# A change to a kernel

A Trainium2 kernel in raw Bass. Each change is traced through the code before it is run; then its result is given, and at the end why.

## The inputs

From the reference program:

~~~python
D_MODEL = 2048
BATCH = 1
SEQ = 512
DEPTH = 1
CHUNK = 64
N_PREV_CHUNKS = 8
BAND = (N_PREV_CHUNKS + 1) * CHUNK
ATTN_HEADS = 8
ATTN_HEAD_DIM = 128
ATTN_WIDTH = ATTN_HEADS * ATTN_HEAD_DIM
REL_CLIP = 128
SSM_WIDTH = D_MODEL // 2
SSM_GROUP = 16
SSM_GROUPS = SSM_WIDTH // SSM_GROUP
SSM_STATE = 64
DT_MIN = 0.001
DT_MAX = 0.1
IN_SPLITS = (ATTN_WIDTH, 2 * ATTN_WIDTH, 3 * ATTN_WIDTH, 3 * ATTN_WIDTH + SSM_WIDTH,
             3 * ATTN_WIDTH + SSM_WIDTH + D_MODEL)
IN_WIDTH = 3 * ATTN_WIDTH + SSM_WIDTH + 2 * D_MODEL
PEER_HEADS = 8
PEER_NKEYS = 128
PEER_EXPERTS = PEER_NKEYS * PEER_NKEYS
PEER_HALF = 128
PEER_QDIM = 2 * PEER_HALF
PEER_TOPK = 16
PEER_BLOCK = 128
PLE_DIM = 256
LN_EPS = 1e-5
kernel_name = "hybrid_chunk_attn_s5_peer_deepnorm"
~~~

The reference program's inputs, by name, type and shape:

~~~text
x: float32 [1, 512, 2048]
p: float32 [1, 1, 512, 256]
ln_in_g: float32 [2048]
ln_in_b: float32 [2048]
w_in: float32 [1, 2048, 8192]
attn_rel_bias: float32 [1, 8, 257]
ssm_lam_re: float32 [1, 64, 64]
ssm_lam_im: float32 [1, 64, 64]
ssm_log_dt: float32 [1, 64]
ssm_b_re: float32 [1, 64, 64, 16]
ssm_b_im: float32 [1, 64, 64, 16]
ssm_c_re: float32 [1, 64, 16, 64]
ssm_c_im: float32 [1, 64, 16, 64]
ssm_d: float32 [1, 64, 16]
w_ssm_glu: float32 [1, 1024, 1024]
w_attn_up: float32 [1, 1024, 2048]
w_ssm_up: float32 [1, 1024, 2048]
w_mix_out: float32 [1, 2048, 2048]
ln1_g: float32 [1, 2048]
ln1_b: float32 [1, 2048]
w_peer_q: float32 [1, 2048, 2048]
peer_sub_keys: float32 [1, 8, 2, 128, 128]
peer_u: float32 [1, 16384, 2048]
peer_v: float32 [1, 16384, 2048]
ple_w_in: float32 [1, 256, 2048]
ple_norm_g: float32 [1, 2048]
ple_w_gate: float32 [1, 2048, 2048]
ln2_g: float32 [1, 2048]
ln2_b: float32 [1, 2048]
~~~

## The kernel

This version passes the check below. Parts that the changes do not touch are left out, as marked.

~~~python
import concourse.bass as bass
import numpy as np
from concourse import mybir
F32 = mybir.dt.float32
F32R = mybir.dt.float32r
U32 = mybir.dt.uint32
ALU = mybir.AluOpType
ACT = mybir.ActivationFunctionType
AX = mybir.AxisListType
P = 128
S = 512
D = 2048
TT = S // P
# ... lines 14 to 20 left out
CB_G = 8
CB_Q = CB_G // 2
QN = GROUPS // 2
RH, NK, TOPK = 8, 128, 16
EB = NK
# ... lines 26 to 34 stand in the diff
SL = 2048
HALF = SL // 2
N_IN = 64
N_GLU = 4
N_UP = 16
N_OUT, N_Q, N_GATE = 16, 16, 16
N_U, N_V = 128, 128
AT_GLU = N_IN
AT_UP = AT_GLU + N_GLU
AT_OUT = AT_UP + N_UP
AT_Q = AT_OUT + N_OUT
AT_GATE = AT_Q + N_Q
AT_U = AT_GATE + N_GATE
AT_V = AT_U + N_U
N_SLABS = AT_V + N_V
# ... lines 50 to 73 left out
        last = eng.scalar_tensor_tensor(o_im, ta, -1.0, tb, ALU.mult, ALU.subtract)
    else:
        last = eng.tensor_tensor(o_im, ta, tb, ALU.add)
    eng.drain()
    return last
def build_trunk(nc, x, p_t, vecs, weights, band_ext, lam_re, lam_im, log_dt, b_in, c_in, d_skip,
                keys_t, ple_w, out):
    kb = 1024
    base = 1152
    ring_at, a_at = base, base + 48 * kb
    c_at = a_at + 64 * kb
    k_at = c_at + 32 * kb
    w_at = k_at + 2 * kb
    def sb(name, shape, at, dt=F32):
        return nc.alloc_sbuf_tensor_at(name, shape, dt, offset=int(at))
    def w(name, shape, at_kb, dt=F32):
        return sb(name, shape, w_at + at_kb * kb, dt)
    raw = [sb(f"raw{i}", [P, SL], ring_at + 8 * kb * i) for i in range(2)]
    whi = [sb(f"whi{i}", [P, SL], ring_at + 16 * kb + 8 * kb * i, F32R) for i in range(2)]
    wlo = [sb(f"wlo{i}", [P, SL], ring_at + 32 * kb + 8 * kb * i, F32R) for i in range(2)]
    h0_hi = sb("h0_hi", [P, DC, S], a_at, F32R)
    h0_lo = sb("h0_lo", [P, DC, S], a_at + 32 * kb, F32R)
    xt = sb("xt", [P, TT, D], c_at)
    y_attn = sb("y_attn", [P, WC, S], c_at)
    y_ssm = sb("y_ssm", [P, WC, S], c_at + 16 * kb)
    ident = sb("ident", [P, P], k_at)
    iota = sb("iota", [P, P], k_at + 512)
    stat = sb("stat", [P, TT, 4, 6], k_at + 1024)
# ... lines 102 to 107 stand in the diff
    row_sum = sb("row_sum", [P, TT], k_at + 1600)
    row_rec = sb("row_rec", [P, TT], k_at + 1632)
    g_in = w("g_in", [P, D], 0)
    b_ln_in = w("b_ln_in", [P, D], 8)
    q_h = w("q_h", [P, S], 0)
# ... lines 113 to 150 left out
    res = sb("res", [P, TT, D], a_at)
# ... lines 152 to 170 left out
    mt = [w(f"mt{i}", [P, S], 70 + 2 * i) for i in range(2)]
# ... lines 172 to 187 left out
    keys = sb("keys", [P, 2 * RH, NK], c_at + 8 * kb)
    v_all = sb("v_all", [P, TT, 2 * RH, TOPK], c_at + 16 * kb)
    i_all = sb("i_all", [P, TT, 2 * RH, TOPK], c_at + 20 * kb)
    rest = sb("rest", [P, TT, NK], c_at + 24 * kb)
    sel_i = sb("sel_i", [P, TT, P], c_at + 26 * kb)
    sel_j = sb("sel_j", [P, TT, P], c_at + 28 * kb)
    sel_g = sb("sel_g", [P, TT, P], c_at + 30 * kb)
    cand = sb("cand", [P, TT, TOPK, TOPK], c_at)
# ... lines 196 to 211 stand in the diff
    ps_p, ps_s, ps_t, ps_x, ps_y = ps[0:2], ps[2:4], ps[4:6], ps[6], ps[7]
    ps_pt = [ps_t[0], ps_t[1], ps_s[0], ps_s[1]]
    def hot_in(m):
        return ps[2 + m][:, :].rearrange("p (t z b i) -> p z b t i", t=2, z=2, i=4)
    def hot_out(s, m):
        at = HOT * (s % 2) + 2 * m
        return gate_st[s // 2][:, :, at:at + 2, :]
    def dram(name, shape):
        return nc.dram_tensor(name, shape, F32, kind="Internal").ap()
    h0_d = dram("h0_d", [TT, P, D])
# ... lines 222 to 229 stand in the diff
    def sm(name):
        sem[name] = nc.alloc_semaphore(name)
        return sem[name]
    raw_landed = [sm("raw_landed0"), sm("raw_landed1")]
    hi_made, lo_made, blk_done, evac = sm("hi_made"), sm("lo_made"), sm("blk_done"), sm("evac")
    x_landed = [sm(f"x_landed{i}") for i in range(TT)]
    ln_in_landed, ident_made = sm("ln_in_landed"), sm("ident_made")
    var_ready, std_ready, rstd_ready = sm("var_ready"), sm("std_ready"), sm("rstd_ready")
    xn_ready, h_ready, turned = sm("xn_ready"), sm("h_ready"), sm("turned")
# ... lines 239 to 256 left out
    mt_turned, mt_used = sm("mt_turned"), sm("mt_used")
    ple_landed, ln1_landed, pw_done, pw_evac = sm("ple_landed"), sm("ln1_landed"), sm("pw_done"), sm("pw_evac")
    keys_landed, emb_g_landed = sm("keys_landed"), sm("emb_g_landed")
    sq_made, ms_ready, rms_ready = sm("sq_made"), sm("ms_ready"), sm("rms_ready")
    picks_made, exps_made, gates_made, picks_turned = sm("picks_made"), sm("exps_made"), sm("gates_made"), sm("picks_turned")
    pick_gh_made = sm("pick_gh_made")
    hot_made, hot_done, hot_moved, hot_evac = sm("hot_made"), sm("hot_done"), sm("hot_moved"), sm("hot_evac")
    pick_stored = [sm("pick_stored0"), sm("pick_stored1")]
    act_stored = [sm("act_stored0"), sm("act_stored1")]
    aux_landed = [sm("aux_landed0"), sm("aux_landed1")]
# ... lines 267 to 272 stand in the diff
        if first == 0:
            engine.wait_ge(h_ready, t + 1)
        elif t in POOL_TILES[first]:
            engine.wait_ge(pool_h_ready, pool_count(first) + POOL_TILES[first].index(t) + 1)
        else:
            others = [u for u in range(TT) if u not in POOL_TILES[first]]
            engine.wait_ge(h_ready, TT * first - pool_count(first) + others.index(t) + 1)
    block = nc.Block()
    with block:
        @block.sync
        def _(sp):
            def load_slab(n, slot):
                sp.wait_ge(lo_made, 2 * n + 1)
                sp.dma_start(raw[slot][:, :], weights[bass.ds(n, 1), :, :].rearrange("a p n -> (a p) n")
                             ).then_inc(raw_landed[slot], 16)
# ... lines 288 to 307 left out
            with sp.Fori(0, HEADS) as i:
# ... lines 309 to 311 left out
                for b in range(8):
                    load_slab(8 * i + b + 2, b % 2)
                    if b == 1:
                        sp.wait_ge(max_made, TT * i + 1)
                        bias = band_d[bass.ds(i, 1)].rearrange("a p n -> (a p) n")
                        sp.dma_start(band[:, 0:192], bias[:, 0:192]).then_inc(band_landed, 16)
                        sp.dma_start(band[64:P, 192:256], bias[64:P, 192:256]).then_inc(band_landed, 16)
# ... lines 319 to 335 left out
            def row(j):
# ... lines 337 to 347 left out
            sp.dma_start(ln_g[:, :], row(2)).then_inc(ln1_landed, 16)
            sp.dma_start(ln_b[:, :], row(3)).then_inc(ln1_landed, 16)
# ... lines 350 to 357 left out
            sp.dma_start(emb_g[:, :], row(4)).then_inc(emb_g_landed, 16)
            sp.dma_start(keys[:, :, :], keys_t).then_inc(keys_landed, 16)
            slabs_then = (AT_U + 4 * (HOT_FROM + HOT_ITER + 3)) // 2
            with sp.Fori(AT_Q // 2 + 1, slabs_then) as j:
                for s in range(2):
                    load_slab(2 * j + s, s)
            def load_aux(sbn, k):
                sp.dma_start(act_in[k][:, :, :], act_d[bass.ds(sbn, 1)].rearrange("a p b t -> (a p) b t")
                             ).then_inc(aux_landed[k], 16)
                sp.dma_start(gate_in[k][:, :, :].rearrange("p t i -> p (t i)"),
# ... lines 368 to 374 stand in the diff
                    load_slab(2 * j + s, s)
            def expert_pair(j, last):
                for k in range(2):
                    n = AT_V + 8 * j + 4 * k
                    load_slab(n + 2, 0)
                    load_slab(n + 3, 1)
# ... lines 381 to 388 stand in the diff
            with sp.Fori(0, SB // 2 - 1) as j:
                expert_pair(j, False)
# ... lines 391 to 397 stand in the diff
            sp.wait_ge(h0_stored, 16 * TT)
        @block.gpsimd
        def _(pool):
# ... lines 401 to 411 stand in the diff
                                     (pick_stored[0], 16),
                                     (pick_stored[1], 16)):
                pool.sem_inc(counter, credits)
            def scalar_then(out_, a, scalar, b, op0, op1):
# ... lines 416 to 433 left out
            pool.tensor_tensor(R("den"), R("u"), R("w"), ALU.add).then_inc(den_ready, 1)
# ... lines 435 to 497 left out
            def low_part(j, slot):
                for half in range(2):
                    part = slice(half * HALF, (half + 1) * HALF)
                    pool.wait_ge(hi_made, 4 * j + 2 * slot + half + 1)
                    pool.tensor_tensor(wlo[slot][:, part], raw[slot][:, part],
                                       whi[slot][:, part].bitcast(F32), ALU.subtract).then_inc(lo_made, 1)
# ... lines 504 to 515 left out
            def low_parts(first, end):
                with pool.Fori(first, end) as j:
                    for slot in range(2):
                        low_part(j, slot)
            def biases(b, first):
                for n, t in enumerate(POOL_TILES[first]):
                    pool.wait_ge(gained, pool_count(first) + n + 1)
                    pool.tensor_tensor(res[:, t, :], res[:, t, :], b[:, :], ALU.add).then_inc(pool_h_ready, 1)
# ... lines 524 to 540 stand in the diff
                act.activation(std[:, :], std[:, :], ACT.Sqrt).then_inc(std_ready, TT)
            def turned_hi(dst, first):
                for t in range(TT):
                    for g in range(4):
                        act.wait_ge(turned, 16 * first + 4 * t + g + 1)
                        act.activation(dst[:, 4 * g:4 * g + 4, t * P:(t + 1) * P],
                                       ps[4 * (t % 2) + g][:, :].rearrange("p (c t) -> p c t", c=4),
                                       copy).then_inc(turn_hi, 1)
# ... lines 549 to 557 left out
            act.wait_ge(raw_landed[0], 16)
            for half in range(2):
                part = slice(half * HALF, (half + 1) * HALF)
                act.activation(whi[0][:, part], raw[0][:, part], copy).then_inc(hi_made, 1)
# ... lines 562 to 565 left out
            with act.Fori(0, HEADS) as i:
                def split_next(b):
                    nxt = b + 1
                    slot = nxt % 2
                    act.wait_ge(raw_landed[slot], 16 * (4 * i + nxt // 2 + 1))
                    act.wait_ge(blk_done, 8 * i + b + 1)
                    for half in range(2):
                        cols = slice(half * HALF, (half + 1) * HALF)
                        act.activation(whi[slot][:, cols], raw[slot][:, cols], copy).then_inc(hi_made, 1)
                def wait_block(b):
                    act.wait_ge(blk_done, 8 * i + b + 2)
# ... lines 577 to 601 left out
                act.activation(q_h[:, :], ps_p[1][:, :], copy).then_inc(qkv_made, 1)
# ... lines 603 to 608 left out
                act.activation(k_h[:, :], ps_p[0][:, :], copy).then_inc(qkv_made, 1)
# ... lines 610 to 614 left out
                act.activation(h_st[:, :, :, 1:], ps_s[0][:, :].rearrange("p (r q n) -> p r q n", r=2, q=CB_Q),
                               copy).then_inc(h_filled, 1)
                step(3)
                act.activation(v_h[:, :], ps_p[1][:, :], copy).then_inc(qkv_made, 1)
# ... lines 619 to 626 left out
                act.activation(v_keys[:, :, :], ps_t[0][:, :].rearrange("p (k n) -> p k n", k=TT),
                               copy).then_inc(v_made, 1)
# ... lines 629 to 634 left out
                for t in range(TT):
                    act.wait_ge(pt_done, TT * i + t + 1)
                    act.activation(prob_t[:, 0:t + 1, t * P:(t + 1) * P],
                                   ps_pt[t][:, 0:(t + 1) * P].rearrange("p (k n) -> p k n", n=P),
                                   copy).then_inc(pt_made, 1)
# ... lines 640 to 645 left out
                act.activation(y_attn[:, bass.ds(i, 1), :], ps_y[:, :].unsqueeze(1), copy).then_inc(branch_made, 1)
# ... lines 647 to 649 left out
            for hi, y in ((ys_hi, y_ssm), (ya_hi, y_attn)):
                for c in range(0, WC, 2):
                    act.activation(hi[:, c:c + 2, :], y[:, c:c + 2, :], copy).then_inc(split_hi_made, 1)
            def next_hi(at, j, s, used_sem, used):
                slot = (s + 1) % 2
                act.wait_ge(raw_landed[slot], 16 * (at // 2 + j + 1 + s))
                act.wait_ge(used_sem, used)
                for half in range(2):
                    part = slice(half * HALF, (half + 1) * HALF)
                    act.activation(whi[slot][:, part], raw[slot][:, part], copy).then_inc(hi_made, 1)
            with act.Fori(0, N_GLU // 2) as j:
                for s in range(2):
# ... lines 662 to 664 left out
                    for half in range(2):
                        act.wait_ge(blk_done, BLK_GLU + m + half + 1)
                        act.activation(glu_s[half][:, :], ps_p[half][:, :], ACT.Sigmoid).then_inc(evac, 1)
# ... lines 668 to 685 left out
            act.wait_ge(blk_done, BLK_OUT)
            act.wait_ge(h0_stored, 16 * TT)
            for t in range(TT):
                act.dma_start(res[:, t, :], h0_d[t]).then_inc(res_landed, 16)
            def projections(at, blk0, o0, func, start=0, end=DC // 2, more=None):
                with act.Fori(start, end) as j:
                    for s in range(2):
                        o = 2 * j + s
                        next_hi(at, j, s, blk_done, blk0 + o)
                        act.wait_ge(blk_done, blk0 + o + 1)
                        act.wait_ge(mt_turned, o0 + o + 1)
                        act.activation(mt[s][:, :], ps_p[s][:, :], func).then_inc(evac, 1)
# ... lines 698 to 700 left out
            def embedding_out(q):
                t, c = q // 4, q % 4
                act.wait_ge(pw_done, q + 1)
                act.activation(emb[:, t, c * 512:(c + 1) * 512], ps[2 + q % 2][:, :], copy).then_inc(pw_evac, 1)
# ... lines 705 to 714 left out
            def squares(o):
                act.drain()
                act.activation(junk[:, :], emb[:, :, :].rearrange("p t d -> p (t d)")[:, bass.ds(o * 1024, 1024)],
                               ACT.Square, accum_out=sq_sum[:, bass.ds(o, 1)]).then_inc(sq_made, 1)
# ... lines 719 to 723 left out
            def store_picks(it, h):
                act.wait_ge(hot_evac, 2 * it + h + 1)
                act.dma_start(pick_d[:, :, bass.ds(64 * (2 * it + h), 64)].rearrange("b p n -> p b n"),
                              gate_st[h][:, :, :, :].rearrange("p b t i -> p b (t i)")
                              ).then_inc(pick_stored[h], 16)
            def experts(j, hots, stores=False):
                for s in range(4):
                    e = 4 * j + s
                    slot = (s + 1) % 2
                    act.wait_ge(raw_landed[slot], 16 * (AT_U // 2 + 2 * j + (s + 1) // 2 + 1))
                    act.wait_ge(blk_done, BLK_U + e)
                    for half in range(2):
                        part = slice(half * HALF, (half + 1) * HALF)
                        act.activation(whi[slot][:, part], raw[slot][:, part], copy).then_inc(hi_made, 1)
                    if s == 0 and stores:
                        store_picks(j - HOT_FROM - 1, 1)
                    if s == 2 and hots:
                        store_picks(j - HOT_FROM, 0)
# ... lines 742 to 752 stand in the diff
                            act.wait_ge(pick_stored[h], 16 * (it + 1))
                        act.wait_ge(hot_done, 4 * it + s + 1)
                        for m in range(HOT // 2):
                            last = act.activation(hot_out(s, m), hot_in(m)[:, 0], copy)
                        last.then_inc(hot_moved, 1)
            with act.Fori(0, HOT_FROM - 1) as j:
                experts(j, False)
            act.wait_ge(picks_made, 1)
            act.activation(sel_g[:, :, :], sel_g[:, :, :], ACT.Exp).then_inc(exps_made, 1)
# ... lines 762 to 770 stand in the diff
                experts(j, True, True)
            with act.Fori(HOT_FROM + HOT_ITER, HOT_FROM + HOT_ITER + 1) as j:
                experts(j, False, True)
            with act.Fori(HOT_FROM + HOT_ITER + 1, SB) as j:
                experts(j, False)
            def expert_pair(j, last):
                for q in range(8):
                    if last and q == 7:
# ... lines 779 to 794 stand in the diff
                for half in range(2):
                    pe.wait_ge(lo_made, 2 * n + half + 4)
                    for c in range(8 * half, 8 * half + 8):
                        cols = slice(c * P, (c + 1) * P)
                        if chunk_ready is not None:
                            chunk_ready(c)
                        pe.matmul(bank[:, :], whi[slot][:, cols], rhs_hi[:, c, :], start=c == 0, stop=False)
# ... lines 802 to 804 left out
                last.then_inc(blk_done, 1)
# ... lines 806 to 901 left out
            def two_blocks(n, slot, blk, rhs, pieces=False):
                for half in range(2):
                    pe.wait_ge(lo_made, 2 * n + half + 4)
                    pe.wait_ge(evac, blk - BLK_GLU + half + 1)
# ... lines 906 to 908 left out
                    for c in range(WC):
                        if pieces and c % 2 == 0:
                            pe.wait_ge(split_lo_made, c // 2 + 1)
                        part = slice(half * HALF + c * P, half * HALF + (c + 1) * P)
# ... lines 913 to 916 left out
                    last.then_inc(blk_done, 1)
# ... lines 918 to 924 left out
            def projections(at, blk0, o0, rhs_hi, rhs_lo, second, chunk_ready=None):
                def first(o, s, ready=None):
                    pe.wait_ge(evac, blk0 + o - BLK_GLU + 1)
                    block_of(ps_p[s], s, at + o, rhs_hi, rhs_lo, ready)
                def then(o, s):
                    pe.wait_ge(evac, blk0 + o - BLK_GLU + 3)
                    pe.wait_ge(mt_used, o0 + o + 1)
                    second(o, s).then_inc(mt_turned, 1)
# ... lines 933 to 965 left out
            def experts(j, hots):
                for s in range(4):
                    e = 4 * j + s
                    pe.wait_ge(evac, BLK_U + e - BLK_GLU + 1)
                    block_of(ps_p[s % 2], s % 2, AT_U + e, h1_hi, h1_lo)
                    if hots:
                        pe.wait_ge(hot_made, e - 4 * HOT_FROM + 1)
                        for k in range(HOT):
                            last = pe.matmul(ps[2 + k // 2][:, (k % 2) * 2 * P:(k % 2 + 1) * 2 * P],
                                             hot_j[:, k, :], hot_g[:, k, :, :].rearrange("p z i -> p (z i)"),
                                             start=True, stop=True)
                        last.then_inc(hot_done, 1)
            with pe.Fori(0, HOT_FROM) as j:
# ... lines 979 to 985 stand in the diff
                experts(j, True)
            with pe.Fori(HOT_FROM + HOT_ITER, SB) as j:
# ... lines 988 to 1003 stand in the diff
                                rows = slice(t * P, (t + 1) * P)
                                part = slice(b * 512, (b + 1) * 512)
                                pe.matmul(bank[:, :], ew_hi[k][:, b, rows], whi[slot][:, part], start=b == 0,
                                          stop=False)
                                pe.matmul(bank[:, :], ew_hi[k][:, b, rows], wlo[slot][:, part], start=False,
                                          stop=False)
                                last = pe.matmul(bank[:, :], ew_lo[k][:, b, rows], whi[slot][:, part],
                                                 start=False, stop=b == 3)
                            last.then_inc(v_done, 1)
        @block.vector
        def _(dve):
            def tt(o, a, b, op):
                return dve.tensor_tensor(o, a, b, op)
            def quarter(tiles, t, c):
                dve.bn_stats(stat[:, t, c, :], tiles[:, t, c * 512:(c + 1) * 512])
            def variance(t):
# ... lines 1020 to 1033 stand in the diff
            def bias(tiles, b, t):
                dve.drain()
                tt(tiles[:, t, :], tiles[:, t, :], b[:, :], ALU.add).then_inc(h_ready, 1)
            def normalised(tiles, g, b, first):
                for t in range(TT):
                    variance(t)
# ... lines 1040 to 1045 left out
            def turned_lo(dst_lo, dst_hi, first):
                for t in range(TT):
                    for g in range(4):
                        dve.wait_ge(turn_hi, 16 * first + 4 * t + g + 1)
                        tt(dst_lo[:, 4 * g:4 * g + 4, t * P:(t + 1) * P],
                           ps[4 * (t % 2) + g][:, :].rearrange("p (c t) -> p c t", c=4),
                           dst_hi[:, 4 * g:4 * g + 4, t * P:(t + 1) * P].bitcast(F32),
                           ALU.subtract).then_inc(turn_lo, 1)
# ... lines 1054 to 1168 left out
            for n, (y, hi, lo) in enumerate(((y_ssm, ys_hi, ys_lo), (y_attn, ya_hi, ya_lo))):
                for c in range(0, WC, 2):
                    dve.wait_ge(split_hi_made, n * WC // 2 + c // 2 + 1)
                    tt(lo[:, c:c + 2, :], y[:, c:c + 2, :], hi[:, c:c + 2, :].bitcast(F32),
                       ALU.subtract).then_inc(split_lo_made, 1)
            def split(src, hi, lo):
                dve.tensor_copy(hi, src)
                dve.drain()
                return tt(lo, src, hi.bitcast(F32), ALU.subtract)
            with dve.Fori(0, WC // 2) as j:
                for s in range(2):
                    m = 2 * j + s
                    dve.wait_ge(evac, m + 3)
                    at = bass.ds(m, 1)
# ... lines 1183 to 1185 left out
                    split(y3, y2_hi[:, at, :], y2_lo[:, at, :]).then_inc(glu_made, 1)
                    dve.drain()
            with dve.Fori(0, DC // 2) as j:
                for s in range(2):
                    d = 2 * j + s
                    dve.wait_ge(sig_made, d + 1)
                    dve.wait_ge(blk_done, BLK_UP + 2 * d + 1)
                    tt(up_a[:, :], ps_p[0][:, :], gates[s][:, 0, :], ALU.mult).then_inc(evac, 1)
                    dve.wait_ge(blk_done, BLK_UP + 2 * d + 2)
                    tt(up_s[:, :], ps_p[1][:, :], gates[s][:, 1, :], ALU.mult).then_inc(evac, 1)
# ... lines 1196 to 1198 left out
                    at = bass.ds(d, 1)
                    split(up_m[:, :].unsqueeze(1), m_hi[:, at, :], m_lo[:, at, :]).then_inc(merged, 1)
                    dve.drain()
            dve.wait_ge(res_landed, 16 * TT)
            for c in range(4):
                with dve.Fori(2 * c, 2 * c + 2) as j:
                    for s in range(2):
                        o = 2 * j + s
                        dve.wait_ge(mt_turned, o + 3)
                        at = bass.ds(o * P, P)
                        dve.scalar_tensor_tensor(res[:, :, at], res[:, :, at], ALPHA,
                                                 ps_t[s][:, :].rearrange("p (t n) -> p t n", t=TT), ALU.mult,
                                                 ALU.add).then_inc(mt_used, 1)
# ... lines 1212 to 1235 left out
            def best_keys(first, end):
                with dve.Fori(first, end) as j:
                    for s in range(2):
                        o = 2 * j + s
                        dve.wait_ge(mt_turned, N_OUT + o + 3)
# ... lines 1241 to 1243 left out
                        at = bass.ds(o, 1)
# ... lines 1245 to 1251 left out
            dve.tensor_scalar(sq_tot[:, :], sq_tot[:, :], 1.0 / D, EPS, ALU.mult, ALU.add).then_inc(ms_ready, 1)
# ... lines 1253 to 1261 left out
            with dve.Fori(0, RH) as j:
                def embed(s):
                    o = 2 * j + s
                    dve.wait_ge(mt_turned, N_OUT + N_Q + o + 3)
                    at = bass.ds(o * P, P)
                    tt(emb_add[:, :, :], ps_t[s][:, :].rearrange("p (t n) -> p t n", t=TT), emb[:, :, at],
                       ALU.mult).then_inc(mt_used, 1)
# ... lines 1269 to 1285 left out
                at = bass.ds(j * TOPK, TOPK)
# ... lines 1287 to 1302 left out
                for eq, sel in ((eq_a, sel_i), (eq_b, sel_j)):
                    dve.tensor_reduce(sel[:, :, at], eq[:, :, :, :], AX.X, ALU.add)
                dve.drain()
            dve.sem_inc(picks_made, 1)
            dve.wait_ge(exps_made, 1)
            g4 = sel_g[:, :, :].rearrange("p t (r k) -> p (t r) k", k=TOPK)
            dve.tensor_reduce(gate_sum[:, :], g4, AX.X, ALU.add)
            dve.drain()
# ... lines 1311 to 1318 stand in the diff
                for z, src in enumerate((pick_i[:, at], pick_j[:, at], pick_gh[:, at].bitcast(F32), pick_gl[:, at])):
                    dve.tensor_copy(cols[:, z, :], src)
                dve.drain()
            def one_hots(s):
                group = slice(HOT * s, HOT * (s + 1))
                rows = iota[:, :].unsqueeze(1).to_broadcast([P, HOT, P])
# ... lines 1325 to 1347 left out
            columns(0)
            one_hots(0).then_inc(hot_made, 1)
            with dve.Fori(0, HOT_ITER - 1) as j:
                for s in range(4):
                    group_after(j, s)
# ... lines 1353 to 1396 stand in the diff
    order = [b for h in range(HEADS)
             for b in (24 + h, h, 8 + h, 16 + h, 32 + 4 * h, 33 + 4 * h, 34 + 4 * h, 35 + 4 * h)]
    parts = [_blocks(i["w_in"][0], DC)[order].reshape(N_IN, P, SL)]
    glu = _blocks(i["w_ssm_glu"][0], WC).reshape(N_GLU, 2, P, HALF).transpose(0, 2, 1, 3)
    parts.append(glu.reshape(N_GLU, P, SL))
# ... lines 1402 to 1440 left out
~~~

## The check

Each version is built for the chip and then run in the instruction-level simulator with its race detector on. The run must end, and the outputs must be finite and agree with the reference within bounds. A version can fail by a data race, a semaphore race, a deadlock, NaN or inf, wrong values, a read of memory that it has not written, or a refusal by the build. The simulator fills memory that was never written with NaN and refuses most reads of bytes that still belong to an earlier tile. The race detector takes semaphore waits and drains, with what follows from them, as order. Queue order serves between TensorE's matmuls and transposes, except in the row-tile case below; on another engine it does not order a compute instruction's write after an earlier compute instruction's read, whatever the distance. It also counts as data races, when nothing orders them, two engines on one PSUM bank and 32-partition quadrant, reads included; two matmuls from different row tiles of one tiling mode into one bank and quadrant; and two Pool instructions in which different Q7 cores both read or both write the same 16 partitions, the cores being counted from each operand's start partition. A wait on an engine's compute instruction covers its earlier compute instructions. Most reads of SBUF or PSUM bytes last written under another tensor's name are refused, padding included.

## Change 1, to the kernel above

~~~diff
--- before.py
+++ after.py
@@ -26,9 +26,14 @@
 SB = EB // 4
 HOT = 8
 HOT_FROM = 2
-HOT_ITER = S // (4 * HOT)
+TD = TT - 1
+SD = TD * P
+HOT_ITER = SD // (4 * HOT)
+PICKS = RH * TOPK
+ROWS = 4
 PLE = 256
-POOL_TILES = ((), (1, 2), (0, 1, 2))
+LN2_ORDER = (TD,) + tuple(range(TD))
+POOL_TILES = ((), (1, 2), LN2_ORDER[:-1])
 EPS = 1e-5
 ALPHA = 2.0 ** 0.25
 SCALE = DH ** -0.5
@@ -102,6 +107,7 @@
     mv = sb("mv", [P, TT, 2], k_at + 1408)
     std = sb("std", [P, TT], k_at + 1440)
     rstd = sb("rstd", [P, TT], k_at + 1472)
+    lane = sb("lane", [P, 1], k_at + 1664)
     shift = sb("shift", [P, TT], k_at + 1504)
     row_max = sb("row_max", [P, TT], k_at + 1536)
     neg_max = sb("neg_max", [P, TT], k_at + 1568)
@@ -196,16 +202,24 @@
     cand_rest = sb("cand_rest", [P, TT, TOPK * TOPK], c_at + 4 * kb)
     eq_a = sb("eq_a", [P, TT, TOPK, TOPK], c_at + 8 * kb)
     eq_b = sb("eq_b", [P, TT, TOPK, TOPK], c_at + 12 * kb)
-    pick_i = sb("pick_i", [P, S], c_at)
-    pick_j = sb("pick_j", [P, S], c_at + 2 * kb)
-    pick_gh = sb("pick_gh", [P, S], c_at + 4 * kb, F32R)
-    pick_gl = sb("pick_gl", [P, S], c_at + 6 * kb)
+    pick_i = sb("pick_i", [P, SD], c_at)
+    pick_j = sb("pick_j", [P, SD], c_at + 2 * kb)
+    pick_gh = sb("pick_gh", [P, SD], c_at + 4 * kb, F32R)
+    pick_gl = sb("pick_gl", [P, SD], c_at + 6 * kb)
     cols = sb("cols", [P, 4, 4 * HOT], c_at + 8 * kb)
-    act_in = [sb("act_in0", [P, 4, S], c_at), w("act_in1", [P, 4, S], 0)]
-    gate_in = [sb("gate_in0", [P, S, 4], c_at + 8 * kb), w("gate_in1", [P, S, 4], 8)]
-    ew_hi = [sb("ew_hi0", [P, 4, S], c_at + 16 * kb, F32R), w("ew_hi1", [P, 4, S], 16, F32R)]
-    ew_lo = [sb("ew_lo0", [P, 4, S], c_at + 24 * kb, F32R), w("ew_lo1", [P, 4, S], 24, F32R)]
-    ew = sb("ew", [P, 4, S], a_at + 56 * kb)
+    act_in = [sb("act_in0", [P, 4, SD], c_at), w("act_in1", [P, 4, SD], 0)]
+    gate_in = [sb("gate_in0", [P, SD, 4], c_at + 8 * kb), w("gate_in1", [P, SD, 4], 8)]
+    ew_hi = [sb("ew_hi0", [P, 4, SD], c_at + 16 * kb, F32R), w("ew_hi1", [P, 4, SD], 16, F32R)]
+    ew_lo = [sb("ew_lo0", [P, 4, SD], c_at + 24 * kb, F32R), w("ew_lo1", [P, 4, SD], 24, F32R)]
+    ew = w("ew", [P, 4, SD], 48)
+    row = [sb(f"row{i}", [P, D], a_at + (32 + 8 * i) * kb) for i in range(ROWS)]
+    expert_f = w("expert_f", [P, PICKS], 66)
+    expert_u = w("expert_u", [P, PICKS], 66.5, U32)
+    cell_f = w("cell_f", [P, PICKS], 67)
+    cell_u = w("cell_u", [P, PICKS], 67.5, U32)
+    gate_p = w("gate_p", [P, PICKS], 68)
+    act_p = w("act_p", [P, PICKS], 68.5)
+    w_now = w("w_now", [P, 8], 69)
     ln2_g = w("ln2_g", [P, D], 32)
     ln2_b = w("ln2_b", [P, D], 40)
     ps = [nc.alloc_psum_tensor(f"bank{i}", [P, S], F32) for i in range(8)]
@@ -222,8 +236,10 @@
     gate_d = dram("gate_d", [2 * DC, P, S])
     u_d = dram("u_d", [P, LC, NC])
     k_d = dram("k_d", [GCH, CB_G, (2 * LC - 1) * GCH])
-    act_d = dram("act_d", [SB, P, 4, S])
-    pick_d = dram("pick_d", [SB, P, S * 4])
+    act_d = dram("act_d", [SB, P, 4, SD])
+    pick_d = dram("pick_d", [SB, P, SD * 4])
+    act_last_d = dram("act_last_d", [EB, P, P])
+    v_rows_d = dram("v_rows_d", [SB, 4, P, 4, 512])
     band_d = dram("band_d", [HEADS, P, 2 * P])
     y_d = dram("y_d", [P, CB_G, NC])
     sem = {}
@@ -267,6 +283,10 @@
     ew_made, v_done, v_added = sm("ew_made"), sm("v_done"), sm("v_added")
     ln2_landed, out_stored = sm("ln2_landed"), sm("out_stored")
     branch_made = sm("branch_made")
+    rows_laid, tables_made = sm("rows_laid"), sm("tables_made")
+    act_landed, row_used = sm("act_landed"), sm("row_used")
+    row_landed = [sm(f"row_landed{i}") for i in range(ROWS)]
+    ew_mul, ew_hi_made = sm("ew_mul"), sm("ew_hi_made")
     def pool_count(first):
         return sum(len(POOL_TILES[n]) for n in range(first))
     def wait_tile(engine, first, t):
@@ -368,7 +388,7 @@
                              pick_d[bass.ds(sbn, 1)].rearrange("a p n -> (a p) n")).then_inc(aux_landed[k], 16)
             for h in range(2):
                 sp.wait_ge(pick_stored[h], 16 * (HOT_ITER + 1))
-                sp.wait_ge(act_stored[h], 16 * 3)
+                sp.wait_ge(act_stored[h], 32 * 2 + 16)
             load_aux(0, 0)
             with sp.Fori(slabs_then, AT_V // 2 + 1) as j:
                 for s in range(2):
@@ -381,8 +401,8 @@
                     if not (last and k == 1):
                         sp.wait_ge(blk_done, BLK_V)
                         for h in range(2):
-                            sp.wait_ge(act_stored[h], 16 * (EB // 2 + 1))
-                        sp.wait_ge(ew_made, 2 * j + k + 1)
+                            sp.wait_ge(act_stored[h], 32 * (EB // 2) + 16)
+                        sp.wait_ge(ew_made, 4 * (2 * j + k) + 1)
                         load_aux(2 * j + k + 1, (k + 1) % 2)
                         load_slab(n + 4, 0)
                         load_slab(n + 5, 1)
@@ -391,7 +411,7 @@
             sp.dma_start(ln2_g[:, :], row(5)).then_inc(ln2_landed, 16)
             sp.dma_start(ln2_b[:, :], row(6)).then_inc(ln2_landed, 16)
             expert_pair(SB // 2 - 1, True)
-            for t in range(TT):
+            for t in LN2_ORDER:
                 wait_tile(sp, 2, t)
                 sp.dma_start(out[t * P:(t + 1) * P, :], res[:, t, :]).then_inc(out_stored, 16)
             sp.wait_ge(out_stored, 16 * TT)
@@ -401,11 +421,13 @@
             pool.memset(ident[:, :], 0.0)
             pool.iota(iota[:, :], [[1, P]], base=0, channel_multiplier=0,
                       allow_small_or_imprecise_dtypes=True)
+            pool.iota(lane[:, :], [[0, 1]], base=0, channel_multiplier=1,
+                      allow_small_or_imprecise_dtypes=True)
             pool.drain()
             pool.affine_select(out=ident[:, :], in_=ident[:, :], compare_op=ALU.not_equal, fill=1.0, base=0,
                                pattern=[[-1, P]], channel_multiplier=1).then_inc(ident_made, 1)
             pool.sem_inc(lo_made, 3)
-            for counter, credits in ((evac, 2), (mt_turned, 2), (mt_used, 2), (v_added, 8), (blk_done, 1),
+            for counter, credits in ((evac, 2), (mt_turned, 2), (mt_used, 2), (v_added, 2 * TD), (blk_done, 1),
                                      (ef_made, 1), (max_made, 1), (pv_done, 1),
                                      (glu_made, 1), (merged, 1), (ew_made, 1), (v_done, 1), (g_stored[0], 16),
                                      (g_stored[1], 16), (k_stored, 16), (act_stored[0], 16), (act_stored[1], 16),
@@ -524,17 +546,41 @@
             low_part(0, 1)
             low_parts(1, AT_Q // 2)
             biases(ln_b, 1)
-            low_parts(AT_Q // 2, N_SLABS // 2)
+            low_parts(AT_Q // 2, AT_V // 2)
+            experts_d = v_rows_d.rearrange("a i p c n -> (a i p) (c n)")
+            cells_d = act_last_d.rearrange("a p t -> (a p t)").unsqueeze(1)
+            def gather_acts(batch):
+                for k in range(8 * batch, 8 * batch + 8):
+                    pool.indirect_dma_start(out=act_p[:, k:k + 1], out_offset=None, in_=cells_d,
+                                            in_offset=bass.IndirectOffsetOnAxis(ap=cell_u[:, k:k + 1], axis=0)
+                                            ).then_inc(act_landed, 16)
+            def gather_row(k):
+                pool.indirect_dma_start(out=row[k % ROWS][:, :], out_offset=None, in_=experts_d,
+                                        in_offset=bass.IndirectOffsetOnAxis(ap=expert_u[:, k:k + 1], axis=0)
+                                        ).then_inc(row_landed[k % ROWS], 16)
+            pool.wait_ge(tables_made, 1)
+            for h in range(2):
+                pool.wait_ge(act_stored[h], 32 * (EB // 2) + 16)
+                pool.wait_ge(pick_stored[h], 16 * (HOT_ITER + 1))
+            pool.wait_ge(rows_laid, 16 * N_V)
+            for k in range(PICKS):
+                if k % 8 == 0:
+                    if k > 0:
+                        pool.wait_ge(act_landed, 16 * k)
+                    gather_acts(k // 8)
+                if k >= ROWS:
+                    pool.wait_ge(row_used, k - ROWS + 1)
+                gather_row(k)
             biases(ln2_b, 2)
         @block.scalar
         def _(act):
             copy = ACT.Copy
-            def normalise(tiles, first, t):
-                act.wait_ge(rstd_ready, TT * first + t + 1)
+            def normalise(tiles, first, t, nth=None):
+                act.wait_ge(rstd_ready, TT * first + (t if nth is None else nth) + 1)
                 act.activation(tiles[:, t, :], tiles[:, t, :], ACT.Identity, bias=shift[:, t:t + 1],
                                scale=rstd[:, t:t + 1]).then_inc(xn_ready, 1)
-            def std_of(first, t):
-                act.wait_ge(var_ready, TT * first + t + 1)
+            def std_of(first, t, nth=None):
+                act.wait_ge(var_ready, TT * first + (t if nth is None else nth) + 1)
                 act.activation(std[:, t:t + 1], std[:, t:t + 1], ACT.Sqrt).then_inc(std_ready, 1)
             def all_stds(first):
                 act.wait_ge(var_ready, TT * (first + 1))
@@ -742,11 +788,16 @@
                     act.wait_ge(blk_done, BLK_U + e + 1)
                     if not hots:
                         act.wait_ge(mt_turned, N_OUT + N_Q + N_GATE + 2)
-                    act.wait_ge(act_stored[s % 2], 16 * (2 * j + s // 2 + 1))
+                    act.wait_ge(act_stored[s % 2], 32 * (2 * j + s // 2) + 16)
                     act.activation(mt[s % 2][:, :], ps_p[s % 2][:, :], ACT.Gelu_apprx_tanh).then_inc(evac, 1)
                     act.drain()
                     act.dma_start(act_d[bass.ds(j, 1), :, s, :].rearrange("a p t -> (a p) t"),
-                                  mt[s % 2][:, :]).then_inc(act_stored[s % 2], 16)
+                                  mt[s % 2][:, 0:SD]).then_inc(act_stored[s % 2], 16)
+                    act.dma_start(act_last_d[bass.ds(e, 1), :, :].rearrange("a p t -> (a p) t"),
+                                  mt[s % 2][:, SD:S]).then_inc(act_stored[s % 2], 16)
+                    act.dma_start(v_rows_d[bass.ds(j, 1), :, :, s, :].rearrange("a i p n -> p (a i) n"),
+                                  weights[bass.ds(AT_V + e, 1), :, :].rearrange("a p (i n) -> (a p) i n", i=4)
+                                  ).then_inc(rows_laid, 16)
                     if hots:
                         it, h = j - HOT_FROM, s // 2
                         if s % 2 == 0:
@@ -762,9 +813,9 @@
             with act.Fori(HOT_FROM - 1, HOT_FROM) as j:
                 experts(j, False)
             act.wait_ge(picks_turned, 1)
-            act.activation(pick_i[:, :], ps_s[0][:, :], copy)
-            act.activation(pick_j[:, :], ps_s[1][:, :], copy)
-            act.activation(pick_gh[:, :], ps_t[0][:, :], copy).then_inc(pick_gh_made, 1)
+            act.activation(pick_i[:, :], ps_s[0][:, 0:SD], copy)
+            act.activation(pick_j[:, :], ps_s[1][:, 0:SD], copy)
+            act.activation(pick_gh[:, :], ps_t[0][:, 0:SD], copy).then_inc(pick_gh_made, 1)
             with act.Fori(HOT_FROM, HOT_FROM + 1) as j:
                 experts(j, True)
             with act.Fori(HOT_FROM + 1, HOT_FROM + HOT_ITER) as j:
@@ -779,16 +830,20 @@
                         continue
                     slot = (q + 1) % 2
                     act.wait_ge(raw_landed[slot], 16 * (AT_V // 2 + 4 * j + (q + 1) // 2 + 1))
-                    act.wait_ge(v_done, 4 * (8 * j + q) + 1)
+                    act.wait_ge(v_done, TD * (8 * j + q) + 1)
                     for half in range(2):
                         part = slice(half * HALF, (half + 1) * HALF)
                         act.activation(whi[slot][:, part], raw[slot][:, part], copy).then_inc(hi_made, 1)
+                    if not (last and q >= 4):
+                        for b in ((0, 1), (2,), (3,), ())[q % 4]:
+                            act.wait_ge(ew_mul, 4 * (2 * j + q // 4) + b + 1)
+                            act.activation(ew_hi[(q // 4 + 1) % 2][:, b, :], ew[:, b, :], copy).then_inc(ew_hi_made, 1)
             with act.Fori(0, SB // 2 - 1) as j:
                 expert_pair(j, False)
             expert_pair(SB // 2 - 1, True)
-            for t in range(TT):
-                std_of(2, t)
-                normalise(res, 2, t)
+            for nth, t in enumerate(LN2_ORDER):
+                std_of(2, t, nth)
+                normalise(res, 2, t, nth)
         @block.tensor
         def _(pe):
             def block_of(bank, slot, n, rhs_hi, rhs_lo, chunk_ready=None):
@@ -979,7 +1034,7 @@
                 experts(j, False)
             pe.wait_ge(gates_made, 1)
             for bank, sel in ((ps_s[0], sel_i), (ps_s[1], sel_j), (ps_t[0], sel_g)):
-                for t in range(TT):
+                for t in range(TD):
                     last = pe.transpose(bank[:, t * P:(t + 1) * P], sel[:, t, :], ident[:, :])
             last.then_inc(picks_turned, 1)
             with pe.Fori(HOT_FROM, HOT_FROM + HOT_ITER) as j:
@@ -988,16 +1043,16 @@
                 experts(j, False)
             with pe.Fori(0, SB // 2) as j:
                 for k in range(2):
-                    pe.wait_ge(ew_made, 2 * j + k + 2)
+                    pe.wait_ge(ew_made, 4 * (2 * j + k + 1) + 1)
                     for c in range(4):
                         q = 4 * k + c
                         n = AT_V + 8 * j + q
                         slot = q % 2
                         if c == 1:
                             pe.wait_ge(evac, BLK_V - BLK_GLU + 2)
-                        for t in range(TT):
+                        for t in range(TD):
                             bank = ps[4 * ((c + 1) % 2) + t]
-                            pe.wait_ge(v_added, 4 * (8 * j + q) + t + 1)
+                            pe.wait_ge(v_added, TD * (8 * j + q) + t + 1)
                             for b in range(4):
                                 if t == 0 and b % 2 == 0:
                                     pe.wait_ge(lo_made, 2 * n + b // 2 + 4)
@@ -1020,14 +1075,14 @@
                 dve.bn_aggr(mv[:, t, :], stat[:, t, :, :].rearrange("p a b -> p (a b)"))
                 dve.drain()
                 dve.tensor_scalar(std[:, t:t + 1], mv[:, t, 1:2], EPS, None, ALU.add).then_inc(var_ready, 1)
-            def scale(first, t):
-                dve.wait_ge(std_ready, TT * first + t + 1)
+            def scale(first, t, nth=None):
+                dve.wait_ge(std_ready, TT * first + (t if nth is None else nth) + 1)
                 dve.reciprocal(rstd[:, t:t + 1], std[:, t:t + 1])
                 dve.drain()
                 dve.scalar_tensor_tensor(shift[:, t:t + 1], mv[:, t, 0:1], -1.0, rstd[:, t:t + 1], ALU.mult,
                                          ALU.mult).then_inc(rstd_ready, 1)
-            def gain(tiles, g, first, t):
-                dve.wait_ge(xn_ready, TT * first + t + 1)
+            def gain(tiles, g, first, t, nth=None):
+                dve.wait_ge(xn_ready, TT * first + (t if nth is None else nth) + 1)
                 last = tt(tiles[:, t, :], tiles[:, t, :], g[:, :], ALU.mult)
                 if t in POOL_TILES[first]:
                     last.then_inc(gained, 1)
@@ -1311,8 +1366,16 @@
             dve.reciprocal(gate_rec[:, :], gate_sum[:, :])
             dve.drain()
             tt(g4, g4, gate_rec[:, :].unsqueeze(2).to_broadcast([P, TT * RH, TOPK]), ALU.mult).then_inc(gates_made, 1)
+            dve.drain()
+            dve.tensor_copy(gate_p[:, :], sel_g[:, TD, :])
+            dve.scalar_tensor_tensor(expert_f[:, :], sel_i[:, TD, :], float(NK), sel_j[:, TD, :], ALU.mult, ALU.add)
+            dve.drain()
+            dve.tensor_copy(expert_u[:, :], expert_f[:, :])
+            dve.tensor_scalar(cell_f[:, :], expert_f[:, :], float(P), lane[:, :], ALU.mult, ALU.add)
+            dve.drain()
+            dve.tensor_copy(cell_u[:, :], cell_f[:, :]).then_inc(tables_made, 1)
             dve.wait_ge(pick_gh_made, 1)
-            tt(pick_gl[:, :], ps_t[0][:, :], pick_gh[:, :].bitcast(F32), ALU.subtract)
+            tt(pick_gl[:, :], ps_t[0][:, 0:SD], pick_gh[:, :].bitcast(F32), ALU.subtract)
             dve.drain()
             def columns(j):
                 at = bass.ds(4 * HOT * j, 4 * HOT)
@@ -1353,44 +1416,89 @@
             for s in range(3):
                 group_after(HOT_ITER - 1, s)
             add_low(4 * HOT_ITER - 1, 3)
-            def weights_of(sbn, k, landed):
-                dve.wait_ge(aux_landed[k], landed)
-                tt(ew[:, :, :], act_in[k][:, :, :], gate_in[k][:, :, :].rearrange("p t i -> p i t"), ALU.mult)
-                dve.drain()
-                if not (isinstance(sbn, int) and sbn == 0):
-                    dve.wait_ge(v_done, 16 * (sbn - 1) + 1)
-                split(ew[:, :, :], ew_hi[k][:, :, :], ew_lo[k][:, :, :]).then_inc(ew_made, 1)
-                dve.drain()
-            weights_of(0, 0, 32)
-            def expert_pair(j, last):
-                for k in range(2):
-                    for c in range(4):
-                        if c == 3 and not (last and k == 1):
-                            weights_of(2 * j + k + 1, (k + 1) % 2, 32 * (j + 1 + k))
-                        for t in range(TT):
-                            dve.wait_ge(v_done, 4 * (8 * j + 4 * k + c) + t + 2)
-                            part = res[:, t, c * 512:(c + 1) * 512]
-                            tt(part, part, ps[4 * ((c + 1) % 2) + t][:, :], ALU.add).then_inc(v_added, 1)
-                            if last and k == 1 and c == 3:
-                                dve.drain()
-                                quarter(res, t, c)
-                                dve.drain()
-                                variance(t)
-                                scale(2, t)
-                                if t == 0:
-                                    dve.wait_ge(ln2_landed, 32)
-                                else:
-                                    gain(res, ln2_g, 2, t - 1)
-                        if last and k == 1 and c < 3:
-                            dve.drain()
-                            for t in range(TT):
-                                quarter(res, t, c)
+            def weighted(k, b):
+                return tt(ew[:, b, :], act_in[k][:, b, :], gate_in[k][:, :, b], ALU.mult)
+            def weighted_lo(k, b):
+                tt(ew_lo[k][:, b, :], ew[:, b, :], ew_hi[k][:, b, :].bitcast(F32), ALU.subtract).then_inc(ew_made, 1)
+            def low_part(j, q):
+                slot = q % 2
+                dve.wait_ge(hi_made, 2 * AT_V + 16 * j + 2 * q + 2)
+                tt(wlo[slot][:, :], raw[slot][:, :], whi[slot][:, :].bitcast(F32), ALU.subtract).then_inc(lo_made, 2)
+            dve.wait_ge(aux_landed[0], 32)
+            for b in range(4):
+                weighted(0, b)
+            dve.drain()
+            for b in range(4):
+                dve.tensor_copy(ew_hi[0][:, b, :], ew[:, b, :])
+            dve.drain()
+            for b in range(4):
+                weighted_lo(0, b)
+            dve.drain()
+            low_part(0, 0)
+            def evacuate(j, q, t):
+                c = q % 4
+                dve.wait_ge(v_done, TD * (8 * j + q) + t + 2)
+                part = res[:, t, c * 512:(c + 1) * 512]
+                tt(part, part, ps[4 * ((c + 1) % 2) + t][:, :], ALU.add).then_inc(v_added, 1)
+            def add_pick(j, q):
+                if q == 0:
+                    dve.wait_ge(act_landed, 128 * (j + 1))
+                    at = bass.ds(8 * j, 8) if not isinstance(j, int) else slice(8 * j, 8 * j + 8)
+                    tt(w_now[:, :], act_p[:, at], gate_p[:, at], ALU.mult)
+                dve.drain()
+                dve.wait_ge(row_landed[q % ROWS], 16 * (8 // ROWS * j + q // ROWS + 1))
+                dve.scalar_tensor_tensor(res[:, TD, :], row[q % ROWS][:, :], w_now[:, q:q + 1], res[:, TD, :],
+                                         ALU.mult, ALU.add).then_inc(row_used, 1)
+            def next_weights(j, q):
+                k, c = q // 4, q % 4
+                nxt = (k + 1) % 2
+                if c == 0:
+                    dve.wait_ge(aux_landed[nxt], 32 * (j + 1 + k))
+                for b in ((), (0,), (1,), (2, 3))[c]:
+                    dve.wait_ge(ew_hi_made, 4 * (2 * j + k) + b + 1)
+                    weighted_lo(nxt, b)
+                for b in ((0, 1), (2,), (3,), ())[c]:
+                    weighted(nxt, b).then_inc(ew_mul, 1)
+            def expert_pair(j):
+                for q in range(8):
+                    add_pick(j, q)
+                    evacuate(j, q, 0)
+                    low_part(j, q + 1)
+                    evacuate(j, q, 1)
+                    next_weights(j, q)
+                    evacuate(j, q, 2)
+            with dve.Fori(0, SB // 2 - 1) as j:
+                expert_pair(j)
+                dve.drain()
+            j = SB // 2 - 1
+            LAST = 7
+            for q in range(LAST):
+                add_pick(j, q)
+                evacuate(j, q, 0)
+                low_part(j, q + 1)
+                evacuate(j, q, 1)
+                if q < 4:
+                    next_weights(j, q)
+                evacuate(j, q, 2)
+                if q >= 4:
                     dve.drain()
-            with dve.Fori(0, SB // 2 - 1) as j:
-                expert_pair(j, False)
-            expert_pair(SB // 2 - 1, True)
-            gain(res, ln2_g, 2, 3)
-            bias(res, ln2_b, 3)
+                    for t in range(TD):
+                        quarter(res, t, q % 4)
+            add_pick(j, LAST)
+            dve.wait_ge(ln2_landed, 32)
+            for nth, t in enumerate(LN2_ORDER):
+                if t < TD:
+                    evacuate(j, LAST, t)
+                dve.drain()
+                for c in (range(4) if t == TD else (3,)):
+                    quarter(res, t, c)
+                dve.drain()
+                variance(t)
+                scale(2, t, nth)
+                if nth > 0:
+                    gain(res, ln2_g, 2, LN2_ORDER[nth - 1], nth - 1)
+            gain(res, ln2_g, 2, LN2_ORDER[3], 3)
+            bias(res, ln2_b, LN2_ORDER[3])
 def _blocks(a, chunks):
     return a.reshape(chunks, P, a.shape[1] // P, P).transpose(2, 1, 0, 3)
 def _slabs(i):
~~~

### Trace

1. Hunks, in the diff's order.
- Constants: `TD` = 3, `SD` = 384, `HOT_ITER` = 12, `PICKS` = 128, `ROWS` = 4, `LN2_ORDER` = (3, 0, 1, 2), and the third entry of `POOL_TILES` becomes (3, 0, 1).
- `lane` is placed at k_at + 1664.
- Pick and aux tiles shrink to 384 tokens. `ew` moves from a_at + 56 KiB to w 48 KiB. Four `row` tiles sit at a_at + 32 to 64 KiB, small tables at w 66 to 69 KiB.
- DRAM: `act_last_d`, `v_rows_d`. New semaphores follow.
- SP: `act_stored` counts 32 per use; `ew_made` counts 4 per group; output order changes.
- Pool: `lane` iota, `v_added` credit 6, low parts end at `AT_V // 2`, gathers added.
- Act: two more DMAs per expert block, `ew_hi` copies, `nth` arguments.
- PE: three token tiles in transposes and V.
- DVE: tables, low parts for V slabs, picked rows, new weight pipeline, new tail.

2. Does `act_stored` still count exactly? The credit is 16 and each use adds two DMAs of 16. The wait is `32 * (2 * j + s // 2) + 16`: 16 at the first use, 48 at the second, 80 at the third. SP's 80 covers both uses per slot of group 0, and a third use waits for 80 itself. The last value is 32 * 64 + 16 = 2064. This closes.

3. Do the hot counts hold? `HOT_ITER` = 384 / 32 = 12, so `64 * (2 * it + h)` ends at 64 * 24 = 1536 = SD * 4. The last pick store is at j = 14. `slabs_then` = (132 + 68) // 2 = 100, so slabs through 199 (e = 67) are loaded before SP waits for the picks, which is enough for j = 14. No deadlock.

4. Are the tables and gathers right? Block i, row j gives expert 128i + j, and `cell_f` adds the token lane: (128i + j) * 128 + lane, below 2^21 and exact in fp32. `act_last_d[e]` receives `mt[:, SD:S]` in (block, row, token) order. `v_rows_d` receives slab AT_V + 4j + s split by block i, so its row (a i p) is the expert and (c n) the column. Gathers wait for `rows_laid` at 16 * 128. `lane` is written before the drain that precedes `ident_made`, beside `iota`. SP's inner `def row(j)` is local and does not hide the list from Pool or DVE.

5. Who still uses w 48 to 54 KiB when `ew` is first written? The h1 declarations are left out, but `block_of(ps_p[s % 2], s % 2, AT_U + e, h1_hi, h1_lo)` reads 16 chunks of 512 fp32 from each, so 32 KiB each through all 128 U blocks. The map has ring 48 KiB, a 64 KiB, c 32 KiB, k 2 KiB, then w. w_at is 1152 bytes + 146 KiB, so against 224 KiB w has under 77 KiB.

6. Could h1 lie elsewhere? The ring carries slabs. a_at to +32 KiB is `res`, kept for the V sum. The old `ew` at a_at + 56 KiB was written in mid-U by the passing code, so no h1 tile fills a_at + 32 to 64 KiB. c_at holds picks, `cols` and aux tiles. So both h1 tiles are in w below `mt` at 70 KiB: 64 of 70 KiB. With two contiguous 32 KiB tiles there, the upper one starts between 32 and 38 KiB, and always covers 48 to 54 KiB. The SP wait on `BLK_V` before loading `act_in1` at w 0 fits this.

7. When does DVE write there? After `add_low(4 * HOT_ITER - 1, 3)` the only wait is `dve.wait_ge(aux_landed[0], 32)`, followed by `weighted(0, b)`, which writes `ew[:, b, :]`. SP issues `load_aux(0, 0)` after slab 199 (e = 67) is issued, with `pick_stored` at 16 * 13 and `act_stored` at 80. None of these waits for `BLK_V`. `load_slab(199)` needs `lo_made` 399, that is slab 197's low part (e = 65), so about 60 U blocks remain.

8. What orders the write against PE? The last pick store chains back only to hot work at e near 55. Slab 197's low part goes back to the block that freed its whi slot, e = 63. Blocks after that read h1 with no order to DVE's write, and later blocks up to e = 127 must still read the old bytes. As written, SP does not supply the missing wait: it loads the remaining slabs after `load_aux`. Every schedule therefore has an unordered write over an operand of the U blocks. The next h1 read would also meet bytes last written under `ew`.

9. Does the low-part hand-over hold? Pool ends with slab 259. `lo_made` is 3 + 2 * 259 = 521 after slab 258, and PE waits 522 and 523 for slab 259. DVE's `low_part(0, 0)` for slab 260 waits only for `hi_made` 522 and adds 2. Act makes hi(260) after block 126 (slab 258), which does not wait for Pool's low(259). So DVE's increment can satisfy PE's wait in place of Pool's: a second fault, at the end of U.

10. The rest of V. `ew_made` 4 * (g + 1) + 1 covers four low parts; SP's 4g + 1 frees the slot of group g - 1. Act's `TD * (8 * j + q) + 1` covers PE's reads of the `ew_hi` slot. Each `add_pick` drains before the previous `res[:, TD, :]` is re-read. `row_used` k - 3 frees the row slot for gather k. For the tail, `h_ready` reaches 7 for tile 2, and Pool's order 3, 0, 1 matches the gains. These close.

11. Ranking: the `ew` write over h1 is expected near U block 66; the `lo_made` mix-up comes about 60 blocks later. At the write, PE reads with no order to it have been issued, so the expected first report is a data race in SBUF; a refusal of the next h1 read is the near alternative.

Verdict before the run: it fails with a data race (chance of passing: 4 in 100).

### Result

The version failed with a data race.

~~~text
RaceCondition: Single-core race (core 0)
WRITE(ew_179) without proper synchronization with prior op READ(h1_lo_129) which is PE instruction #10787, but this WRITE is only synchronized with PE instructions through #10713.
Prior Instruction I-6054 :  PE Matmult out=[dt.float32@bank1_set:[[512, 128], [1, 512]]] in=[dt.float32r@h1_lo_129_set+4096:[[8192, 128], [1, 512]], dt.float32r@whi1_52_set+1024:[[2048, 128], [1, 128]]] start_tensor_calc=False stop_tensor_calc=False tile_size=(128, 128) tile_position=(0, 0) 
Current Instruction I-7878 : DVE TensorTensor wait:S[aux_landed0]>=32 out=[dt.float32@ew_179_set:[[1536, 128], [1, 384]]] in=[dt.float32@act_in0_171_set:[[1536, 128], [1, 384]], dt.float32@gate_in0_173_set:[[1536, 128], [4, 384]]] op=AluOpType.mult 
~~~

## Trying a fix

Steps 5 to 8 found this: the write of `ew_179`, after only `aux_landed0` >= 32, meets PE #10787's read of `h1_lo_129`, ordered only through #10713. DVE needs a wait for `BLK_V` before its first `weighted`; placed there, it also orders `low_part(0, 0)`, step 9's fault.

~~~diff
--- before.py
+++ after.py
@@ -1425,4 +1425,5 @@
                 dve.wait_ge(hi_made, 2 * AT_V + 16 * j + 2 * q + 2)
                 tt(wlo[slot][:, :], raw[slot][:, :], whi[slot][:, :].bitcast(F32), ALU.subtract).then_inc(lo_made, 2)
+            dve.wait_ge(blk_done, BLK_V)
             dve.wait_ge(aux_landed[0], 32)
             for b in range(4):
~~~

All U blocks, hence all h1 reads, then precede `ew`. Block 127 has by then passed its `lo_made` waits for 522 and 523, so DVE's increment for slab 260 comes after them. No deadlock is expected: Pool still makes every U low part, and Act evacuates the banks. The risk is another fault in the V phase or gathers, which this run never reached; the printed counts close. Chance of passing: 77 in 100.

The patched version passed the check.

The pass confirms that a wait for `BLK_V` before the first `weighted` is enough for the check; the patched version was not run on a chip. It cures the overlap and gives up forming the first weights during U. The same line also orders `low_part(0, 0)`, though no run showed step 9's fault alone. That `BLK_V` stands for the end of U is likely, its definition being left out.

## Why change 1 failed

The deciding rule, from the check's statement, is that waits and drains, with what follows from them, must order a write after another engine's earlier read of the same bytes. Before the change, `ew` stood at a_at + 56 KiB, which `row` now takes, so it met no h1 tile. A chip would be harmed (not run): the Trainium skill, in its architecture page, calls unsynchronised access to one memory a real hazard. Later U blocks would multiply by products in place of part of `h1_lo`.

The trace in hindsight. Steps 5 to 8 decided it. Recounted: w has 76.875 KiB; 399 = 3 + 2 * 198, so slab 197, e = 65; 128 - 68 = 60 blocks remain.

Step 6 inferred the h1 placement, because its declarations are left out; the message confirms it for `h1_lo`.

Step 9's second fault stands in the failing version's code, though no run shows it. In the patched version DVE adds its 2 for slab 260 only after PE's waits for slab 259 have passed, and an increment that a wait did not count is safe when it is ordered after that wait.

To carry over. When a buffer is moved, find which tile fills the new bytes and check that the first write there is ordered, directly or through a chain of waits, after the last read of those bytes, not just after its own inputs have landed.
